# A change to a kernel

A Trainium2 kernel in Tile. Each change is traced through the code before it is run; then its result is given, and at the end why.

## The inputs

From the reference program:

~~~python
D_MODEL = 2048
BATCH = 1
SEQ = 256
DEPTH = 2
N_EVEN = (DEPTH + 1) // 2
N_ODD = DEPTH // 2
EPS = 1e-6
A_HEADS = 8
A_QK_DIM = 64
A_V_DIM = 2 * A_QK_DIM
A_QK_WIDTH = A_HEADS * 2 * A_QK_DIM
A_WIDTH = A_HEADS * A_V_DIM
ROPE_THETA = 500000.0
ROPE_DIM = A_QK_DIM // 4
Q_BLOCK = 128
B_GROUPS = 8
B_GROUP_DIM = 128
B_WIDTH = B_GROUPS * B_GROUP_DIM
B_CHUNK = 128
EVEN_IN = 2 * A_QK_WIDTH + A_WIDTH + 2 * B_WIDTH
EVEN_OUT = A_WIDTH + B_WIDTH
C_EXPAND = 128
C_HEADS = D_MODEL // C_EXPAND
C_DK = C_EXPAND
C_DV = D_MODEL // C_HEADS
C_WIDTH = C_HEADS * C_DK
C_CHUNK = 64
ODD_IN = 5 * C_WIDTH
FFN_HIDDEN = ((8 * D_MODEL // 3 + 255) // 256) * 256
kernel_name = "hybrid_diffattn_gmlp_hgrn2_encoder"
_first_inputs = setup_inputs
_narrow_inputs = setup_inputs
~~~

The reference program's inputs, by name, type and shape:

~~~text
x: float32 [1, 256, 2048]
mix_norm: float32 [2, 2048]
even_w_in: float32 [1, 2048, 5120]
even_w_out: float32 [1, 2048, 2048]
diff_lq1: float32 [1, 64]
diff_lk1: float32 [1, 64]
diff_lq2: float32 [1, 64]
diff_lk2: float32 [1, 64]
diff_subln: float32 [1, 128]
gmlp_ln_g: float32 [1, 1024]
gmlp_ln_b: float32 [1, 1024]
gmlp_w_s: float32 [1, 8, 128, 128]
gmlp_b_s: float32 [1, 8, 128]
hgrn_w_in: float32 [1, 2048, 10240]
hgrn_w_out: float32 [1, 2048, 2048]
hgrn_lower_bounds: float32 [2, 2, 2048]
hgrn_g_norm: float32 [1, 2048]
ffn_norm: float32 [2, 2048]
ffn_w_gate: float32 [2, 2048, 5632]
ffn_w_up: float32 [2, 2048, 5632]
ffn_w_down: float32 [2, 5632, 2048]
final_norm: float32 [2048]
~~~

## The kernel

This version passes the check below.

~~~python
import math
from contextlib import ExitStack
import numpy as np
import concourse.bass as bass
import concourse.tile as tile
from concourse import mybir
from concourse.masks import make_identity
from concourse._compat import with_exitstack
F32 = mybir.dt.float32
F32R = mybir.dt.float32r
U8 = mybir.dt.uint8
BF16 = mybir.dt.bfloat16
AF = mybir.ActivationFunctionType
ALU = mybir.AluOpType
AX = mybir.AxisListType
PSUM = bass.MemoryType.PSUM
P = 128
S = 256
D = 2048
NB = 512
KG = 4
HID = 5632
HEADS_A = 8
HEADS_C = 16
EPS = 1e-6
LAM_INIT = 0.8 - 0.6 * math.exp(-0.3 * 0)
GELU_C = math.sqrt(2.0 / math.pi)
LEVELS = (1, 2, 4, 8, 16, 32, 64)
SM_MIX, SM_FFN, SM_GN, SM_LB, SM_BS, SM_SUB, SM_COS, SM_SIN = 0, 32, 64, 80, 144, 152, 153, 169
SM_N = 185
def _ap(base, offset, dims):
    return bass.AP(base.tensor, base.offset + offset, [list(base.ap[0])] + [list(d) for d in dims])
AHEAD = 400
ALIGN = 128
WLO_BUFS = 2
class Lazy:
    def __init__(self, makers=()):
        self.makers = list(makers)
        self.made = []
    def get(self, i):
        while len(self.made) <= i:
            self.made.append(self.makers[len(self.made)]())
        return self.made[i]
class Groups:
    def __init__(self, halves):
        self.halves = halves
    def get(self, i):
        return self.halves.get(2 * i + 1)
@with_exitstack
def trunk(ctx: ExitStack, tc: tile.TileContext, ins, out):
    nc = tc.nc
    const = ctx.enter_context(tc.tile_pool(name="const", bufs=1))
    small = ctx.enter_context(tc.tile_pool(name="small", bufs=4))
    align = ctx.enter_context(tc.tile_pool(name="align", bufs=1))
    align.tile([P, ALIGN // 4], F32, name="pad")
    wpool = ctx.enter_context(tc.tile_pool(name="wpool", bufs=3))
    hpool = ctx.enter_context(tc.tile_pool(name="hpool", bufs=4))
    xpool = ctx.enter_context(tc.tile_pool(name="xpool", bufs=4))
    tmp = ctx.enter_context(tc.tile_pool(name="tmp", bufs=3))
    psum = {}
    psum_scope = ExitStack()
    def banks(name, **counts):
        psum_scope.close()
        psum.clear()
        for tag, n in counts.items():
            psum[tag] = psum_scope.enter_context(
                tc.tile_pool(name=f"ps_{tag}_{name}", bufs=n, space=PSUM, reuse_waits="tile"))
    def bank(tag, shape, name):
        return psum[tag].tile(shape, F32, tag=tag, name=name)
    ctx.callback(lambda: psum_scope.close())
    banks("e", tr=2, sc=2, mm=4)
    sm = const.tile([P, SM_N], F32, name="sm")
    nc.scalar.dma_start(sm, ins["smalls"])
    ident = const.tile([P, P], F32, name="ident")
    make_identity(nc, ident)
    mhalf = const.tile([P, 4], F32, name="mhalf")
    nc.gpsimd.memset(mhalf, -0.5)
    warm = const.tile([P, 4], F32, name="warm")
    nc.scalar.activation(warm, mhalf, AF.Exp)
    marks = {}
    pieces = []
    def tick():
        while pieces:
            try:
                next(pieces[0])
                return
            except StopIteration:
                pieces.pop(0)
    def finish_pieces():
        while pieces:
            tick()
    def stream(w, nbs, kgs, xs, name, after=None, fine=False, by_block=False, ahead=True):
        pss = [[bank("mm", [P, NB], f"{name}{nb}_ps{b}") for b in range(2)] for nb in nbs]
        last = len(kgs) - 1
        held = []
        xs.get(0)
        for i, kg, nb, ps in [(i, kg, nb, ps) for i, kg in enumerate(kgs) for nb, ps in zip(nbs, pss)]:
            raw = wpool.tile([P, KG, NB], F32, tag="raw", name=f"{name}_raw{i}")
            whi = wpool.tile([P, KG, NB], F32R, tag="whi", name=f"{name}_whi{i}")
            wlo = wpool.tile([P, KG, NB], F32R, tag="wlo", name=f"{name}_wlo{i}", bufs=WLO_BUFS)
            step = 1 if fine and i == 0 else KG
            for k in range(0, KG, step):
                d = slice(k, k + step)
                nc.sync.dma_start(raw[:, d], w[nb, kg, :, d])
                with ExitStack() as order:
                    if not fine:
                        order.enter_context(tc.high_priority(offset=AHEAD))
                    elif i == 0 and k > 0:
                        order.enter_context(tc.issue_after(marks["act"]))
                        order.enter_context(tc.issue_after(marks["dve"]))
                    nc.scalar.copy(whi[:, d], raw[:, d])
                    nc.vector.tensor_tensor(wlo[:, d], raw[:, d], whi[:, d].bitcast(F32), op=ALU.subtract)
            if ahead and i < last:
                xs.get(i + 1)
            held.append((i, xs.get(i), whi, wlo))
            if by_block and i == last - 1:
                continue
            order = [(g, k, b) for g in held for k in range(KG) for b in range(2)]
            if by_block and i == last:
                order = [(g, k, b) for b in range(2) for g in held for k in range(KG)]
            held = []
            for n, ((j, (xh, xl), hi, lo), k, b) in enumerate(order):
                sl = slice(b * P, (b + 1) * P)
                first = j == 0 and k == 0
                end = j == last and k == KG - 1
                nc.tensor.matmul(ps[b], xh[:, k, sl], hi[:, k, :], start=first, stop=False)
                nc.tensor.matmul(ps[b], xh[:, k, sl], lo[:, k, :], start=False, stop=False)
                nc.tensor.matmul(ps[b], xl[:, k, sl], hi[:, k, :], start=False, stop=end)
                if n == KG - 1:
                    if after is not None:
                        after(nb, i, False)
                    tick()
            if after is not None:
                after(nb, i, True)
            tick()
        return pss
    def at_end(f):
        return lambda nb, i, end: f(i) if end else None
    def sumsq(t, ss, col, name):
        for b in range(2):
            junk = tmp.tile([P, NB], BF16, tag="junk", name=f"{name}_j{b}", bufs=2)
            nc.scalar.activation(junk, t[:, b, :], AF.Square, accum_out=ss[:, b, col:col + 1])
    def rsqrt(ms, n, name):
        r = small.tile([P, n], F32, tag="rstd", name=f"{name}_rstd")
        nc.gpsimd.tensor_tensor(r, ms, mhalf[:, :n], op=ALU.pow)
        return r
    def rsqrt_mean(total, n, width, name):
        ms = small.tile([P, width], F32, tag="ms", name=f"{name}_ms")
        nc.vector.tensor_scalar(ms, total, 1.0 / n, EPS, op0=ALU.mult, op1=ALU.add)
        return rsqrt(ms, width, name)
    def halves_T(src, pool, tag, name, gains=None):
        xt = []
        def half(h):
            if not xt:
                xt.append(pool.tile([P, 2, KG, S], F32R, tag=tag, name=f"{name}_x"))
            xh, xl = xt[0][:, 0], xt[0][:, 1]
            tp = bank("tr", [P, 2, S], f"{name}_tp{h}")
            for c in range(2):
                f0 = (h * 2 + c) * P
                for b in range(2):
                    nc.tensor.transpose(tp[:, c, b * P:(b + 1) * P], src[:, b, f0:f0 + P], ident)
            if gains is None:
                d = slice(h * 2, h * 2 + 2)
                nc.scalar.copy(xh[:, d, :], tp)
                nc.vector.tensor_tensor(xl[:, d, :], tp, xh[:, d, :].bitcast(F32), op=ALU.subtract)
            else:
                for c in range(2):
                    k = h * 2 + c
                    g = gains[k]
                    marks["act"] = nc.scalar.activation(xh[:, k, :], tp[:, c, :], AF.Copy, scale=g).ins
                    marks["dve"] = nc.vector.scalar_tensor_tensor(
                        out=xl[:, k, :], in0=tp[:, c, :], scalar=g, in1=xh[:, k, :].bitcast(F32),
                        op0=ALU.mult, op1=ALU.subtract).ins
            return xh, xl
        return [lambda: half(0), lambda: half(1)]
    def to_T(*args):
        a, b = halves_T(*args)
        a()
        return b()
    def gain_cols(base, nb):
        return [sm[:, base + nb * 4 + c:base + nb * 4 + c + 1] for c in range(4)]
    def mean_square(tiles, name):
        ss = small.tile([P, 2, 4], F32, tag="ss", name=f"{name}_ss")
        r = []
        def add(nb):
            sumsq(tiles[nb], ss, nb, f"{name}_{nb}")
            if nb == 3:
                tot = small.tile([P, 2], F32, tag="tot", name=f"{name}_tot")
                nc.vector.tensor_reduce(tot, ss, axis=AX.X, op=ALU.add)
                r.append(rsqrt_mean(tot, D, 2, name))
        return add, r
    h = []
    def norm(base, name, load=False):
        state = []
        def make(nb, half):
            if half == 0:
                if load:
                    t = hpool.tile([P, 2, NB], F32, tag="h", name=f"h{nb}")
                    for c in range(4) if nb == 0 else (slice(0, NB),):
                        f = slice(c * P, (c + 1) * P) if nb == 0 else c
                        q = nc.scalar if nb == 0 and c % 2 else nc.sync
                        q.dma_start(t[:, :, f], ins["x"][:, nb * NB + f.start:nb * NB + f.stop].rearrange("(b p) f -> p b f", p=P))
                    h.append(t)
                if nb == 0:
                    state.extend(mean_square(h, name))
                parts[nb] = halves_T(h[nb], xpool, "xT", f"{name}{nb}", gain_cols(base, nb))
            x = parts[nb][half]()
            if half == 1 and not load:
                state[0](nb)
            return x
        parts = {}
        xs = Lazy([lambda nb=nb, half=half: make(nb, half) for nb in range(4) for half in range(2)])
        def squares(nb, i, end):
            if not end:
                return
            with tc.issue_after(marks["act"]):
                state[0](i)
        return xs, lambda: state[1][0], squares
    ALLK = [0, 1, 2, 3]
    def residual(nb, pd):
        for b in range(2):
            nc.vector.tensor_tensor(h[nb][:, b, :], pd[b], h[nb][:, b, :], op=ALU.add)
    P1, P2, P3, P4, P5, P6, P7 = range(7)
    PAIRS = "NSNSNSNN"
    def gate_up(l, j, xs, combos, fx, name, plain, after):
        pattern = "N" * 8 if plain else PAIRS
        bk = [bank("mm", [P, NB], f"{name}_ps{i}") for i in range(4 if plain else 7)]
        uses = {"S": [P1, P2, P3, P6, P7, P4, P5], "N": [0, 1, 2, 3] if plain else [P2, P4, P5, P3]}
        seen, final = set(), {b: p for p in range(8) for b in uses[pattern[p]]}
        def product(b, p, x, w, end):
            (xh, xl), (hi, lo) = x, w
            nc.tensor.matmul(bk[b], xh, hi, start=b not in seen, stop=False)
            nc.tensor.matmul(bk[b], xh, lo, start=False, stop=False)
            nc.tensor.matmul(bk[b], xl, hi, start=False, stop=end and final[b] == p)
            seen.add(b)
        for p in range(8):
            raw = wpool.tile([P, 4, NB], F32, tag="raw", name=f"{name}_raw{p}")
            whi = wpool.tile([P, 4, NB], F32R, tag="whi", name=f"{name}_whi{p}")
            wlo = wpool.tile([P, 4, NB], F32R, tag="wlo", name=f"{name}_wlo{p}", bufs=WLO_BUFS)
            nc.sync.dma_start(raw, ins["w_gu"][l][j, p])
            fast = pattern[p] == "S"
            with tc.high_priority(offset=AHEAD):
                d = slice(0, 3 if fast else 4)
                nc.scalar.copy(whi[:, d], raw[:, d])
                if fast:
                    t = fx.tile([P, 4, NB], F32, tag="t", name=f"{name}_t{p}")
                    thi = fx.tile([P, 4, NB], F32R, tag="thi", name=f"{name}_thi{p}")
                    tlo = fx.tile([P, 4, NB], F32R, tag="tlo", name=f"{name}_tlo{p}")
                    nc.vector.tensor_tensor(t[:, 0:2], raw[:, 0:3:2], raw[:, 3:4].broadcast_to([P, 2, NB]), op=ALU.add)
                    nc.vector.tensor_tensor(t[:, 2], t[:, 0], raw[:, 2], op=ALU.add)
                    nc.vector.tensor_tensor(t[:, 3], t[:, 2], raw[:, 1], op=ALU.add)
                    nc.scalar.copy(thi, t)
                nc.vector.tensor_tensor(wlo[:, d], raw[:, d], whi[:, d].bitcast(F32), op=ALU.subtract)
                if fast:
                    nc.vector.tensor_tensor(tlo, t, thi.bitcast(F32), op=ALU.subtract)
            xs.get(min(p + 1, 7))
            xh, xl = xs.get(p)
            k0 = p % 2 * 2
            def x(c, b):
                s = slice(b * P, (b + 1) * P)
                return xh[:, k0 + c, s], xl[:, k0 + c, s]
            def w(i):
                return whi[:, i], wlo[:, i]
            if plain:
                for b, c, i in ((0, 0, 0), (0, 1, 1), (1, 0, 0), (1, 1, 1), (2, 0, 3), (2, 1, 2), (3, 0, 3), (3, 1, 2)):
                    product(b, p, x(c, b % 2), w(i), c == 1)
                    if (b, c) == (1, 1):
                        tick()
            elif fast:
                def sums(i):
                    return combos[p][0][:, i], combos[p][1][:, i]
                def tw(i):
                    return thi[:, i], tlo[:, i]
                product(P1, p, x(0, 0), w(0), True)
                product(P2, p, x(1, 0), w(1), True)
                product(P3, p, sums(2), w(2), True)
                product(P6, p, sums(1), tw(2), True)
                product(P7, p, sums(3), tw(1), True)
                product(P4, p, x(1, 1), tw(3), True)
                product(P5, p, sums(0), tw(0), True)
            else:
                for c in range(2):
                    product(P2, p, x(c, 0), w(c), c == 1)
                for c in range(2):
                    product(P4, p, x(c, 1), w(c), c == 1)
                for c in range(2):
                    product(P5, p, x(c, 1), w(3 - c), c == 1)
                for c in range(2):
                    product(P3, p, (combos[p][0][:, c], combos[p][1][:, c]), w(3 - c), c == 1)
            after(p, bk)
            tick()
        return bk
    def make_combos(xs, cp, combos, name):
        for p in range(8):
            xh, xl = xs.get(p)
            xt = _ap(xh, 0, [[KG * S, 2], [S, KG], [1, S]]).bitcast(F32)
            k0 = p % 2 * 2
            n = 4 if PAIRS[p] == "S" else 2
            c = [cp.tile([P, n, P], F32R, tag=f"c{p}{i}", name=f"{name}_c{p}{i}", bufs=1) for i in range(2)]
            parts = tmp.tile([P, 2, n, P], F32, tag="hh", name=f"{name}_cp{p}", bufs=2)
            def x(k, b):
                return xt[:, :, k0 + k, b * P:(b + 1) * P]
            if n == 4:
                nc.vector.tensor_tensor(parts[:, :, 0], x(0, 1), x(1, 1), op=ALU.subtract)
                nc.vector.tensor_tensor(parts[:, :, 1], parts[:, :, 0], x(0, 0), op=ALU.subtract)
                nc.vector.tensor_tensor(parts[:, :, 2], parts[:, :, 1], x(1, 0), op=ALU.add)
                nc.vector.tensor_tensor(parts[:, :, 3], x(0, 0), x(0, 1), op=ALU.subtract)
            else:
                for k in range(2):
                    nc.vector.tensor_tensor(parts[:, :, k], x(k, 0), x(k, 1), op=ALU.subtract)
            nc.vector.tensor_tensor(parts[:, 0], parts[:, 0], parts[:, 1], op=ALU.add)
            nc.scalar.copy(c[0], parts[:, 0])
            nc.vector.tensor_tensor(c[1], parts[:, 0], c[0].bitcast(F32), op=ALU.subtract)
            combos.append(c)
            yield
    def ffn(l, xs, rstd, following):
        with tc.tile_pool(name=f"hT{l}", bufs=3, reuse_waits="tile") as hp:
            scope = ExitStack()
            fx = scope.enter_context(tc.tile_pool(name=f"fx{l}", bufs=1, reuse_waits="tile"))
            combos = []
            def r(b):
                return rstd()[:, b:b + 1]
            def silu(g, src, b, n):
                sg = fx.tile([P, NB], F32, tag="u", name=f"{n}_s{b}", bufs=3)
                nc.scalar.activation(sg, src, AF.Sigmoid, scale=r(b))
                nc.vector.scalar_tensor_tensor(out=g, in0=src, scalar=r(b), in1=sg, op0=ALU.mult, op1=ALU.mult)
            def gated(out, src, b, g):
                nc.vector.scalar_tensor_tensor(out=out, in0=src, scalar=r(b), in1=g, op0=ALU.mult, op1=ALU.mult)
            for blocks in (range(0, 2), range(2, 5), range(5, 8), range(8, 11)):
                halves = Lazy()
                for j in blocks:
                    n = f"f{l}_{j}"
                    plain = j == 0
                    if plain:
                        pieces.append(make_combos(xs, fx, combos, f"x{l}"))
                    elif j == 1:
                        finish_pieces()
                    early = {}
                    gs = [tmp.tile([P, NB], F32, tag="sg", name=f"{n}_g{b}", bufs=2) for b in range(2)]
                    def after(p, bk):
                        if p in (1, 3) and halves.makers:
                            halves.get(len(halves.makers) - (2 if p == 1 else 1))
                        if not plain and p == PAIRS.rindex("S"):
                            with tc.high_priority(offset=2 * AHEAD):
                                u1, u2, u3 = [fx.tile([P, NB], F32, tag="u", name=f"{n}_u{i}", bufs=3) for i in range(3)]
                                nc.scalar.copy(u1, bk[P1])
                                nc.vector.tensor_tensor(u2, bk[P6], u1, op=ALU.add)
                                nc.vector.tensor_tensor(u3, bk[P7], u2, op=ALU.add)
                                early["u"] = u1, u2, u3
                    bk = gate_up(l, j, xs, combos, fx, n, plain, after)
                    hh = tmp.tile([P, 2, NB], F32, tag="hh", name=f"{n}_hh", bufs=2)
                    with tc.high_priority(offset=2 * AHEAD):
                        if plain:
                            for b in range(2):
                                silu(gs[b], bk[b], b, n)
                                gated(hh[:, b], bk[2 + b], b, gs[b])
                        else:
                            u1, u2, u3 = early["u"]
                            nc.vector.tensor_tensor(gs[0], bk[P2], u1, op=ALU.add)
                            nc.vector.tensor_tensor(gs[1], bk[P4], u3, op=ALU.add)
                            nc.vector.tensor_tensor(hh[:, 0], bk[P5], u2, op=ALU.subtract)
                            nc.vector.tensor_tensor(hh[:, 1], bk[P5], u3, op=ALU.subtract)
                            nc.vector.tensor_tensor(hh[:, 0], bk[P3], hh[:, 0], op=ALU.add)
                            for b in range(2):
                                silu(gs[b], gs[b], b, n)
                            for b in range(2):
                                gated(hh[:, b], hh[:, b], b, gs[b])
                    halves.makers.extend(halves_T(hh, hp, "hT", f"{n}T"))
                last = blocks[0] == 8
                if last:
                    scope.close()
                    if l == 1:
                        final_tiles(scope)
                end = len(blocks) - 1
                def late(nb, i, done):
                    if (nb, i, done) == (0, 0, True):
                        halves.get(2 * end)
                    if (nb, i, done) == (1, 0, False):
                        halves.get(2 * end + 1)
                def finish(nb, pd):
                    if last and l == 1:
                        final_block(nb, pd)
                    else:
                        residual(nb, pd)
                name = f"f{l}d{blocks[0]}_"
                hts = Groups(halves)
                for nb, pd in enumerate(stream(ins["w_down"][l], [0, 1], list(blocks), hts, name, after=late, ahead=False)):
                    finish(nb, pd)
                for nb in (2, 3):
                    [pd] = stream(ins["w_down"][l], [nb], list(blocks), hts, name, after=following if last else None,
                                  by_block=last and l == 1 and nb == 3)
                    finish(nb, pd)
            scope.close()
    xs, rstd, squares = norm(SM_MIX, "e", load=True)
    even = ExitStack()
    ep = even.enter_context(tc.tile_pool(name="even", bufs=6, reuse_waits="tile"))
    cos = sm[:, SM_COS:SM_COS + 16].rearrange("p (b o d) -> p b o d", b=2, o=1).broadcast_to([P, 2, 8, 8])
    sin = sm[:, SM_SIN:SM_SIN + 16].rearrange("p (b o d) -> p b o d", b=2, o=1).broadcast_to([P, 2, 8, 8])
    def proj(nb, name, **kw):
        [ps] = stream(ins["even_w_in"], [nb], ALLK, Groups(xs), f"e_{name}", **kw)
        t = ep.tile([P, 2, NB], F32, tag="tok", name=f"e_{name}t")
        return ps, t
    def plain(nb, name, **kw):
        ps, t = proj(nb, name, **kw)
        for b in range(2):
            nc.vector.tensor_scalar(t[:, b, :], ps[b], rstd()[:, b:b + 1], None, op0=ALU.mult)
        return t
    def roped(nb, name, **kw):
        t = plain(nb, name, **kw)
        v = t.rearrange("p b (g d) -> p b g d", d=64)
        x1, x2 = v[:, :, :, 0:8], v[:, :, :, 8:16]
        r = [ep.tile([P, 2, 8, 8], F32, tag=f"rope{i}", name=f"e_{name}r{i}", bufs=1) for i in range(4)]
        nc.gpsimd.tensor_tensor(r[0], x1, cos, op=ALU.mult)
        nc.gpsimd.tensor_tensor(r[1], x2, sin, op=ALU.mult)
        nc.gpsimd.tensor_tensor(r[2], x2, cos, op=ALU.mult)
        nc.gpsimd.tensor_tensor(r[3], x1, sin, op=ALU.mult)
        nc.gpsimd.tensor_tensor(x1, r[0], r[1], op=ALU.subtract)
        nc.gpsimd.tensor_tensor(x2, r[2], r[3], op=ALU.add)
        return t
    def gelu(nb, name, **kw):
        ps, t = proj(nb, name, **kw)
        for b in range(2):
            yh = ep.tile([P, NB], F32, tag="yh", name=f"e_{name}yh{b}", bufs=2)
            nc.vector.tensor_scalar(yh, ps[b], rstd()[:, b:b + 1], 0.5, op0=ALU.mult, op1=ALU.mult)
            w = ep.tile([P, NB], F32, tag="gw", name=f"e_{name}w{b}", bufs=2)
            nc.scalar.activation(w, yh, AF.Square, scale=2.0)
            nc.vector.tensor_scalar(w, w, 0.044715, 1.0, op0=ALU.mult, op1=ALU.add)
            nc.vector.tensor_tensor(w, w, yh, op=ALU.mult)
            nc.scalar.activation(w, w, AF.Tanh, scale=2.0 * GELU_C)
            nc.vector.scalar_tensor_tensor(out=t[:, b, :], in0=w, scalar=1.0, in1=yh, op0=ALU.add, op1=ALU.mult)
        return t
    def attention(half, qt, kt, vt, o):
        qks, es, aTs = {}, {}, {}
        def cols(hh):
            return slice(hh * P, (hh + 1) * P)
        def t1(hh):
            n = f"a{half}_{hh}"
            tp = bank("tr", [P, 2, S], f"{n}_tp")
            for i, t in enumerate((qt, kt)):
                for b in range(2):
                    nc.tensor.transpose(tp[:, i, b * P:(b + 1) * P], t[:, b, cols(hh)], ident)
            hi = ep.tile([P, 2, S], F32R, tag="qkh", name=f"{n}_qkh", bufs=1)
            lo = ep.tile([P, 2, S], F32R, tag="qkl", name=f"{n}_qkl", bufs=1)
            nc.scalar.copy(hi, tp)
            nc.vector.tensor_tensor(lo, tp, hi.bitcast(F32), op=ALU.subtract)
            qks[hh] = (hi, lo)
        def s(hh):
            n = f"a{half}_{hh}"
            hi, lo = qks[hh]
            nz = small.tile([P, 2, 2], F32, tag="mx", name=f"{n}_nz")
            zs = small.tile([P, 2, 2], F32, tag="zs", name=f"{n}_zs")
            scs = [bank("sc", [P, 2, S], f"{n}_sc{c}") for c in range(2)]
            e2 = []
            for c in range(2):
                rows = slice(c * 64, (c + 1) * 64)
                for qb in range(2):
                    q = slice(qb * P, (qb + 1) * P)
                    nc.tensor.matmul(scs[c][:, qb, :], hi[rows, 0, q], hi[rows, 1, :], start=True, stop=False)
                    nc.tensor.matmul(scs[c][:, qb, :], hi[rows, 0, q], lo[rows, 1, :], start=False, stop=False)
                    nc.tensor.matmul(scs[c][:, qb, :], lo[rows, 0, q], hi[rows, 1, :], start=False, stop=True)
            for c in range(2):
                nc.vector.tensor_reduce(nz[:, c], scs[c], axis=AX.X, op=ALU.max)
                nc.vector.tensor_scalar(nz[:, c], nz[:, c], -0.125, None, op0=ALU.mult)
                e = ep.tile([P, 2, S], F32, tag="e", name=f"{n}_e{c}", bufs=3)
                for qb in range(2):
                    nc.scalar.activation(e[:, qb, :], scs[c][:, qb, :], AF.Exp, bias=nz[:, c, qb:qb + 1],
                                         scale=0.125, accum_out=zs[:, c, qb:qb + 1])
                e2.append(e)
            nc.vector.reciprocal(zs, zs)
            nc.vector.tensor_scalar(zs[:, 1], zs[:, 1], neglam, None, op0=ALU.mult)
            a = e2[0]
            for qb in range(2):
                nc.vector.tensor_scalar(a[:, qb, :], a[:, qb, :], zs[:, 0, qb:qb + 1], None, op0=ALU.mult)
                nc.vector.scalar_tensor_tensor(out=a[:, qb, :], in0=e2[1][:, qb, :], scalar=zs[:, 1, qb:qb + 1],
                                               in1=a[:, qb, :], op0=ALU.mult, op1=ALU.add)
            es[hh] = a
        def t2(hh):
            n = f"a{half}_{hh}"
            tp2 = bank("tr", [P, 2, S], f"{n}_tp2")
            for qb in range(2):
                for kc in range(2):
                    nc.tensor.transpose(tp2[:, kc, qb * P:(qb + 1) * P], es[hh][:, qb, kc * P:(kc + 1) * P], ident)
            aTs[hh] = ep.tile([P, 2, S], F32, tag="aT", name=f"{n}_aT", bufs=2)
            nc.scalar.copy(aTs[hh], tp2)
        def v(hh):
            n = f"a{half}_{hh}"
            av = bank("sc", [P, 2, P], f"{n}_av")
            for qb in range(2):
                for kc in range(2):
                    nc.tensor.matmul(av[:, qb, :], aTs[hh][:, kc, qb * P:(qb + 1) * P], vt[:, kc, cols(hh)],
                                     start=kc == 0, stop=kc == 1)
            ss = small.tile([P, 2], F32, tag="ss2", name=f"{n}_ss")
            for qb in range(2):
                junk = tmp.tile([P, P], BF16, tag="junk", name=f"{n}_j{qb}", bufs=2)
                nc.scalar.activation(junk, av[:, qb, :], AF.Square, accum_out=ss[:, qb:qb + 1])
            r = rsqrt_mean(ss, P, 2, n)
            nc.vector.tensor_tensor(o[:, :, cols(hh)], av, r.unsqueeze(2).broadcast_to([P, 2, P]), op=ALU.mult)
        for step in ([(t1, 0)], [(s, 0)], [(t1, 1)], [(t2, 0)], [(s, 1)], [(v, 0), (t1, 2)], [(t2, 1)], [(s, 2)],
                     [(v, 1), (t1, 3)], [(t2, 2)], [(s, 3)], [(v, 2)], [(t2, 3)], [(v, 3)]):
            for f, hh in step:
                f(hh)
            yield
    o = []
    neglam = subg = None
    for half in range(2):
        qt = roped(half, f"q{half}", **(dict(fine=True, after=squares) if half == 0 else {}))
        if half == 0:
            lamv = ep.tile([P, 4, 64], F32, tag="lamv", name="lamv", bufs=1)
            nc.sync.dma_start(lamv, ins["lam_vecs"].rearrange("(o a) d -> o a d", o=1).broadcast_to([P, 4, 64]))
            lamp = ep.tile([P, 2, 64], F32, tag="lamp", name="lamp", bufs=1)
            nc.vector.tensor_tensor(lamp, lamv[:, 0::2, :], lamv[:, 1::2, :], op=ALU.mult)
            lams = const.tile([P, 2], F32, name="lams")
            nc.vector.tensor_reduce(lams, lamp, axis=AX.X, op=ALU.add)
            lame = const.tile([P, 2], F32, name="lame")
            nc.scalar.activation(lame, lams, AF.Exp)
            neglam = const.tile([P, 1], F32, name="neglam")
            nc.vector.tensor_tensor(neglam, lame[:, 1:2], lame[:, 0:1], op=ALU.subtract)
            nc.vector.tensor_scalar(neglam, neglam, -LAM_INIT, None, op0=ALU.add)
            subg = const.tile([P, 1], F32, name="subg")
            nc.vector.tensor_scalar(subg, sm[:, SM_SUB:SM_SUB + 1], 1.0 - LAM_INIT, None, op0=ALU.mult)
            wsT = ep.tile([P, 8, P], F32, tag="wsT", name="wsT", bufs=1)
            nc.sync.dma_start(wsT, ins["w_sT"])
            lng = ep.tile([P, 1024], F32, tag="lng", name="lng", bufs=1)
            nc.sync.dma_start(lng, ins["ln_g"].rearrange("(o f) -> o f", o=1).broadcast_to([P, 1024]))
            lnb = ep.tile([P, 1024], F32, tag="lnb", name="lnb", bufs=1)
            nc.sync.dma_start(lnb, ins["ln_b"].rearrange("(o f) -> o f", o=1).broadcast_to([P, 1024]))
        kt = roped(2 + half, f"k{half}")
        vt = plain(4 + half, f"v{half}")
        finish_pieces()
        ot = ep.tile([P, 2, NB], F32, tag="o", name=f"oa{half}", bufs=4)
        o.append(ot)
        pieces.append(attention(half, qt, kt, vt, ot))
    vb = [gelu(8 + half, f"b{half}") for half in range(2)]
    for b in range(2):
        st = small.tile([P, 2, 6], F32, tag="bn", name=f"bn{b}")
        for half in range(2):
            nc.vector.bn_stats(st[:, half, :], vb[half][:, b, :])
        mv = small.tile([P, 2], F32, tag="mv", name=f"mv{b}")
        nc.vector.bn_aggr(mv, st)
        r = small.tile([P, 1], F32, tag="lnr", name=f"lnr{b}")
        nc.vector.tensor_scalar(r, mv[:, 1:2], EPS, None, op0=ALU.add)
        nc.gpsimd.tensor_tensor(r, r, mhalf[:, 0:1], op=ALU.pow)
        for half in range(2):
            v = vb[half][:, b, :]
            f = slice(half * NB, (half + 1) * NB)
            nc.vector.tensor_scalar(v, v, mv[:, 0:1], r, op0=ALU.subtract, op1=ALU.mult)
            nc.gpsimd.tensor_tensor(v, v, lng[:, f], op=ALU.mult)
            nc.gpsimd.tensor_tensor(v, v, lnb[:, f], op=ALU.add)
    def spatial(half, u, ob, later=0):
        for _ in range(later):
            yield
        for gp in range(2):
            sv = bank("sc", [P, 2, 2, P], f"sv{half}_{gp}")
            for gi in range(2):
                g = half * 4 + gp * 2 + gi
                c = slice((gp * 2 + gi) * P, (gp * 2 + gi + 1) * P)
                nc.tensor.matmul(sv[:, gi], wsT[:, g, :], vb[half][:, :, c], start=True, stop=True)
            for gi in range(2):
                g = half * 4 + gp * 2 + gi
                c = slice((gp * 2 + gi) * P, (gp * 2 + gi + 1) * P)
                nc.vector.scalar_tensor_tensor(out=ob[:, :, c], in0=sv[:, gi], scalar=sm[:, SM_BS + g:SM_BS + g + 1],
                                               in1=u[:, :, c], op0=ALU.add, op1=ALU.mult)
            yield
    for half in range(2):
        o.append(ep.tile([P, 2, NB], F32, tag="o", name=f"ob{half}", bufs=4))
    xo = Lazy([lambda i=i: to_T(o[i], xpool, "xT", f"eo{i}", [subg[:, 0:1]] * 4 if i < 2 else None) for i in range(4)])
    u = gelu(6, "u0")
    finish_pieces()
    pieces.append(spatial(0, u, o[2], later=2))
    def early(i):
        if i == 2:
            finish_pieces()
        if i < 3:
            xo.get(i)
    u = gelu(7, "u1", after=at_end(early))
    for _ in spatial(1, u, o[3]):
        pass
    xs, rstd, _ = norm(SM_FFN, "f0")
    for nb in range(4):
        [pd] = stream(ins["even_w_out"], [nb], ALLK, xo, "eout",
                      after=at_end(lambda i: i < 3 and xs.get(2 * i + 1)) if nb == 3 else None)
        if nb == 0:
            even.close()
        residual(nb, pd)
    xs1, rstd1, _ = norm(SM_MIX + 16, "c")
    banks("f0", tr=1, mm=7)
    def following(nb, i, end):
        at = {(2, 0, True): 0, (2, 1, False): 1, (2, 1, True): 2, (2, 2, False): 3, (3, 0, True): 4, (3, 1, True): 5}
        if (nb, i, end) in at:
            xs1.get(at[nb, i, end])
    ffn(0, xs, rstd, following)
    xs, rstd = xs1, rstd1
    banks("c", tr=2, sc=2, mm=4)
    odd = ExitStack()
    op = odd.enter_context(tc.tile_pool(name="odd", bufs=2, reuse_waits="tile"))
    def proj_c(nb, name, **kw):
        return stream(ins["hgrn_w_in"], [nb], ALLK, Groups(xs), f"c_{name}", **kw)[0]
    def gated(ps, t, times_x):
        for b in range(2):
            r = rstd()[:, b:b + 1]
            nc.scalar.activation(t[:, b, :], ps[b], AF.Sigmoid, scale=r)
            if times_x:
                nc.vector.scalar_tensor_tensor(out=t[:, b, :], in0=ps[b], scalar=r, in1=t[:, b, :],
                                               op0=ALU.mult, op1=ALU.mult)
    def scan_pair(pair, qt, ft, vt, o):
        n = f"s{pair}"
        hc = (pair % 2) * 2
        qs = op.tile([P, 2, S], F32, tag="qs", name=f"{n}_qs", bufs=1)
        F = op.tile([P, 2, 2, S], F32, tag="F", name=f"{n}_F")
        Q = op.tile([P, 2, 2, S], F32, tag="Q", name=f"{n}_Q")
        K = op.tile([P, 2, 2, S], F32, tag="K", name=f"{n}_K")
        kd = op.tile([P, 2, S], F32, tag="kd", name=f"{n}_kd", bufs=1)
        A = op.tile([P, 2, 2, S], F32, tag="A", name=f"{n}_A")
        def transposed(t, name):
            tp = bank("tr", [P, 2, S], f"{n}_{name}")
            for i in range(2):
                for b in range(2):
                    nc.tensor.transpose(tp[:, i, b * P:(b + 1) * P], t[:, b, (hc + i) * P:(hc + i + 1) * P], ident)
            return tp
        nc.scalar.copy(qs, transposed(qt, "tq"))
        for d in (1, 0):
            tp = transposed(ft[1 - d], f"tf{d}")
            for i in range(2):
                hd = pair * 2 + i
                nc.vector.tensor_scalar(F[:, d, i, :], tp[:, i, :], omlb[:, 1 - d, hd:hd + 1], lb[:, 1 - d, hd:hd + 1],
                                        op0=ALU.mult, op1=ALU.add)
            nc.vector.tensor_scalar(K[:, 1 - d], F[:, d], -1.0, 1.0, op0=ALU.mult, op1=ALU.add)
        nc.vector.tensor_tensor(Q, qs.unsqueeze(1).broadcast_to([P, 2, 2, S]), F, op=ALU.mult)
        nc.vector.tensor_tensor(kd, K[:, 0], K[:, 1], op=ALU.add)
        yield
        yield
        def scores(name, stat, mov):
            sc = bank("sc", [P, 2, 2, P], f"{n}_{name}")
            for i in range(2):
                for b in range(2):
                    nc.tensor.matmul(sc[:, i, b, :], stat(i, b), mov(i, b), start=True, stop=True)
            return sc
        def mask(j):
            return masks[:, j, :].unsqueeze(1).unsqueeze(1).broadcast_to([P, 2, 2, P])
        diag = _ap(A, 0, [[512, 2], [384, 2], [1, P]])
        sc = scores("ld", lambda i, b: kd[:, i, b * P:(b + 1) * P], lambda i, b: qs[:, i, b * P:(b + 1) * P])
        nc.vector.tensor_copy(diag, sc)
        yield
        L = S
        for m in LEVELS:
            npair = P // (2 * m)
            dims = [[2 * m, S // m], [2 * S + m, 2], [1, m]]
            def comb(X, i, b):
                return _ap(X, i * S + b * P, [[2 * m, npair], [2 * S + m, 2], [1, m]])
            kc = op.tile([P, 2, S], F32, tag="kc", name=f"{n}_kc{m}")
            nc.scalar.copy(kc, _ap(K, 0, dims))
            if m == 1:
                qc = tmp.tile([P, 2, S], F32, tag="sg", name=f"{n}_qc", bufs=2)
                nc.scalar.copy(qc, _ap(Q, 0, dims))
            sc = scores(f"l{m}", lambda i, b: kc[:, i, b * P:(b + 1) * P],
                        lambda i, b: qc[:, i, b * P:(b + 1) * P] if m == 1 else comb(Q, i, b))
            for X, t_off, t_dir in ((K, 2 * L + 1, -2 * L - 1), (Q, 1, 2 * L - 1)):
                by = _ap(F, t_off, [[2, L], [t_dir, 2], [0, m]])
                nc.vector.tensor_tensor(_ap(X, 0, dims), _ap(X, 0, dims), by, op=ALU.mult)
            if m < 64:
                nc.vector.tensor_tensor(_ap(F, 0, [[1, 2 * L]]), _ap(F, 0, [[2, 2 * L]]), _ap(F, 1, [[2, 2 * L]]), op=ALU.mult)
                L //= 2
            nc.vector.copy_predicated(diag, mask(LEVELS.index(m)), sc)
            yield
        sc = scores("lx", lambda i, b: K[:, b, i, b * P:(b + 1) * P], lambda i, b: Q[:, 1 - b, i, (1 - b) * P:(2 - b) * P])
        nc.scalar.copy(_ap(A, P, [[512, 2], [P, 2], [1, P]]), sc)
        yield
        av = bank("sc", [P, 2, 2, P], f"{n}_av")
        for i in range(2):
            for b in range(2):
                for s in range(2):
                    nc.tensor.matmul(av[:, b, i, :], A[:, i, s, b * P:(b + 1) * P], vt[:, s, (hc + i) * P:(hc + i + 1) * P],
                                     start=s == 0, stop=s == 1)
        nc.scalar.copy(o[:, :, hc * P:(hc + 2) * P].rearrange("p b (h d) -> p b h d", h=2), av)
    def scan(hg, qt, ft, vt, ot):
        a, b = [scan_pair(hg * 2 + pr, qt, ft, vt, ot) for pr in range(2)]
        for _ in range(2):
            next(a)
            yield
        active = [b, a]
        while active:
            for g in list(active):
                if next(g, "done") == "done":
                    active.remove(g)
                yield
        add_o[0](hg)
    masks = lb = omlb = None
    add_o = []
    o = []
    for hg in range(4):
        ps = proj_c(12 + hg, f"i{hg}")
        vt = op.tile([P, 2, NB], F32, tag="v", name=f"v{hg}")
        for b in range(2):
            nc.scalar.activation(vt[:, b, :], ps[b], AF.Copy, scale=rstd()[:, b:b + 1])
        if hg == 0:
            mraw = op.tile([P, 8, P], F32, tag="Q", name="mraw")
            nc.scalar.dma_start(mraw[:, 0:7], ins["masks"])
            masks = op.tile([P, 8, P], U8, tag="masks", name="masks", bufs=1)
            nc.gpsimd.tensor_copy(masks[:, 0:7], mraw[:, 0:7])
            lraw = sm[:, SM_LB:SM_LB + 64].rearrange("p (d l h) -> p d l h", d=2, l=2)
            lmx = const.tile([P, 2, 16], F32, name="lmx")
            nc.vector.tensor_tensor(lmx, lraw[:, :, 0], lraw[:, :, 1], op=ALU.max)
            lex = const.tile([P, 2, 2, 16], F32, name="lex")
            for l in range(2):
                nc.vector.tensor_tensor(lex[:, :, l], lraw[:, :, l], lmx, op=ALU.subtract)
            nc.scalar.activation(lex, lex, AF.Exp)
            lsum = const.tile([P, 2, 16], F32, name="lsum")
            nc.vector.tensor_tensor(lsum, lex[:, :, 0], lex[:, :, 1], op=ALU.add)
            nc.vector.reciprocal(lsum, lsum)
            for l in range(2):
                nc.vector.tensor_tensor(lex[:, :, l], lex[:, :, l], lsum, op=ALU.mult)
            lb = const.tile([P, 2, 16], F32, name="lb")
            nc.vector.tensor_tensor(lb, lex[:, :, 0], lex[:, :, 1], op=ALU.add)
            nc.vector.tensor_tensor(lb, lb, lex[:, :, 0], op=ALU.subtract)
            omlb = const.tile([P, 2, 16], F32, name="omlb")
            nc.vector.tensor_scalar(omlb, lb, -1.0, 1.0, op0=ALU.mult, op1=ALU.add)
        qt = op.tile([P, 2, NB], F32, tag="q", name=f"q{hg}", bufs=1)
        gated(proj_c(hg, f"q{hg}"), qt, True)
        ft = []
        for d in range(2):
            ps = proj_c(4 + 4 * d + hg, f"f{d}{hg}")
            t = op.tile([P, 2, NB], F32, tag=f"f{d}", name=f"f{d}_{hg}", bufs=1)
            if d == 0:
                finish_pieces()
            gated(ps, t, False)
            ft.append(t)
        ot = op.tile([P, 2, NB], F32, tag="o", name=f"o{hg}", bufs=4)
        o.append(ot)
        if hg == 0:
            add_o.extend(mean_square(o, "o"))
        pieces.append(scan(hg, qt, ft, vt, ot))
    xo = Lazy()
    gts = []
    def early(i):
        if i < 3:
            xo.get(i)
    for nb in range(4):
        ps = proj_c(16 + nb, f"g{nb}", after=at_end(early) if nb == 3 else None)
        gt = tmp.tile([P, 2, NB], F32, tag="hh", name=f"g{nb}t", bufs=2)
        gated(ps, gt, True)
        if nb == 3:
            finish_pieces()
        nc.vector.tensor_tensor(o[nb], gt, o[nb], op=ALU.mult)
        xo.makers.append(lambda nb=nb: to_T(o[nb], xpool, "xT", f"co{nb}", gain_cols(SM_GN, nb)))
    ro = add_o[1][0]
    xs, rstd, _ = norm(SM_FFN + 16, "f1")
    for nb in range(4):
        [pd] = stream(ins["hgrn_w_out"], [nb], ALLK, xo, "cout",
                      after=at_end(lambda i: i < 3 and xs.get(2 * i + 1)) if nb == 3 else None)
        if nb == 0:
            odd.close()
        for b in range(2):
            nc.vector.scalar_tensor_tensor(out=h[nb][:, b, :], in0=pd[b], scalar=ro[:, b:b + 1], in1=h[nb][:, b, :],
                                           op0=ALU.mult, op1=ALU.add)
    banks("f1", tr=1, mm=7)
    def final_tiles(scope):
        nonlocal fn, fo, fss, pre
        fp = scope.enter_context(tc.tile_pool(name="fin", bufs=1, reuse_waits="tile"))
        fn = fp.tile([P, D], F32, name="fn")
        nc.scalar.dma_start(fn, ins["final_norm"].rearrange("(o f) -> o f", o=1).broadcast_to([P, D]))
        fo = fp.tile([P, 2, D], F32, name="fo")
        fss = fp.tile([P, 2, 4], F32, name="fss")
        pre = fp.tile([P, 2], F32, name="pre")
    fn = fo = fss = pre = None
    def final_block(nb, pd):
        f = slice(nb * NB, (nb + 1) * NB)
        if nb < 3:
            residual(nb, pd)
            sumsq(h[nb], fss, nb, f"fin_{nb}")
            for b in range(2):
                nc.gpsimd.tensor_tensor(fo[:, b, f], h[nb][:, b, :], fn[:, f], op=ALU.mult)
            if nb == 2:
                nc.vector.tensor_reduce(pre, fss[:, :, 0:3], axis=AX.X, op=ALU.add)
                nc.vector.tensor_scalar(pre, pre, 1.0 / D, EPS, op0=ALU.mult, op1=ALU.add)
            return
        for b in range(2):
            t = h[nb][:, b, :]
            nc.vector.tensor_tensor(t, pd[b], t, op=ALU.add)
            junk = tmp.tile([P, NB], BF16, tag="junk", name=f"fin_3_j{b}", bufs=2)
            nc.scalar.activation(junk, t, AF.Square, accum_out=fss[:, b, 3:4])
            ms = small.tile([P, 1], F32, tag="ms", name=f"fin_ms{b}")
            nc.vector.scalar_tensor_tensor(out=ms, in0=fss[:, b, 3:4], scalar=1.0 / D, in1=pre[:, b:b + 1],
                                           op0=ALU.mult, op1=ALU.add)
            r = rsqrt(ms, 1, f"fin{b}")
            nc.vector.tensor_scalar(fo[:, b, 0:NB], fo[:, b, 0:NB], r, None, op0=ALU.mult)
            nc.scalar.activation(fo[:, b, NB:2 * NB], fo[:, b, NB:2 * NB], AF.Copy, scale=r)
            nc.sync.dma_start(out[b * P:(b + 1) * P, 0:2 * NB], fo[:, b, 0:2 * NB])
            nc.vector.scalar_tensor_tensor(out=fo[:, b, f], in0=t, scalar=r, in1=fn[:, f], op0=ALU.mult, op1=ALU.mult)
            nc.scalar.activation(fo[:, b, 2 * NB:3 * NB], fo[:, b, 2 * NB:3 * NB], AF.Copy, scale=r)
            nc.sync.dma_start(out[b * P:(b + 1) * P, 2 * NB:], fo[:, b, 2 * NB:])
    ffn(1, xs, rstd, None)
def _blocks(w):
    k, n = w.shape
    return np.ascontiguousarray(w.reshape(k // (P * KG), KG, P, n // NB, NB).transpose(3, 0, 2, 1, 4))
def _pairs(gate, up):
    k, n = gate.shape
    g, u = [w.reshape(k // (2 * P), 2, P, n // NB, NB).transpose(3, 0, 2, 1, 4) for w in (gate, up)]
    return np.ascontiguousarray(np.concatenate([g, u[:, :, :, ::-1]], axis=3))
def _cols(a):
    a = np.asarray(a)
    a = a.reshape(-1, a.shape[-1] // P, P)
    return a.transpose(2, 0, 1).reshape(P, -1)
def _rope_tables():
    half = 8
    inv = np.float32(500000.0) ** (-np.arange(half, dtype=np.float32) / np.float32(half))
    ang = np.arange(S, dtype=np.float32)[:, None] * inv.astype(np.float32)[None, :]
    def lay(t):
        return t.astype(np.float32).reshape(2, P, half).transpose(1, 0, 2).reshape(P, 2 * half)
    return lay(np.cos(ang)), lay(np.sin(ang))
def _masks():
    i = np.arange(P)
    out = np.zeros((P, 7, P), np.float32)
    for j, m in enumerate(LEVELS):
        out[:, j] = (i[:, None] // (2 * m) == i[None, :] // (2 * m)) & (i[:, None] // m != i[None, :] // m)
    return out
def _arrays(i):
    i = {k: np.asarray(v) for k, v in i.items()}
    cos, sin = _rope_tables()
    smalls = np.concatenate([
        _cols(i["mix_norm"]), _cols(i["ffn_norm"]), _cols(i["hgrn_g_norm"]), _cols(i["hgrn_lower_bounds"]),
        _cols(i["gmlp_b_s"][0]), _cols(i["diff_subln"]), cos, sin], axis=1)
    assert smalls.shape == (P, SM_N)
    a = {
        "x": np.ascontiguousarray(i["x"][0]),
        "smalls": np.ascontiguousarray(smalls),
        "lam_vecs": np.concatenate([i["diff_lq1"], i["diff_lk1"], i["diff_lq2"], i["diff_lk2"]], axis=0),
        "w_sT": np.ascontiguousarray(i["gmlp_w_s"][0].transpose(2, 0, 1)),
        "ln_g": np.ascontiguousarray(i["gmlp_ln_g"][0]),
        "ln_b": np.ascontiguousarray(i["gmlp_ln_b"][0]),
        "masks": _masks(),
        "final_norm": np.ascontiguousarray(i["final_norm"]),
        "even_w_in": _blocks(i["even_w_in"][0]),
        "even_w_out": _blocks(i["even_w_out"][0]),
        "hgrn_w_in": _blocks(i["hgrn_w_in"][0]),
        "hgrn_w_out": _blocks(i["hgrn_w_out"][0]),
    }
    for l in range(2):
        a[f"w_down{l}"] = _blocks(i["ffn_w_down"][l])
        a[f"w_gu{l}"] = _pairs(i["ffn_w_gate"][l], i["ffn_w_up"][l])
    return a
def kernel(**inputs):
    import concourse.bacc as bacc
    from concourse.bass_utils import run_bass_kernel_spmd
    nc = bacc.Bacc("TRN2", target_bir_lowering=False, num_devices=1)
    arrays = _arrays(inputs)
    ins = {k: nc.dram_tensor(f"in_{k}", a.shape, mybir.dt.from_np(a.dtype), kind="ExternalInput").ap()
           for k, a in arrays.items()}
    for k in ("gu", "down"):
        ins[f"w_{k}"] = [ins[f"w_{k}{l}"] for l in range(2)]
    out = nc.dram_tensor("out_0", (S, D), F32, kind="ExternalOutput").ap()
    with tile.TileContext(nc) as tc:
        trunk(tc, ins, out)
    r = run_bass_kernel_spmd(nc, [{f"in_{k}": a for k, a in arrays.items()}], core_ids=[0])
    return r.results[0]["out_0"].reshape(1, S, D)
~~~

## The check

Each version is built for the chip and then run in the instruction-level simulator with its race detector on. The run must end, and the outputs must be finite and agree with the reference within bounds. A version can fail by a data race, a semaphore race, a deadlock, NaN or inf, wrong values, a read of memory that it has not written, or a refusal by the build. The simulator fills memory that was never written with NaN and refuses most reads of bytes that still belong to an earlier tile. Tile gives a tile its slot at its first write; tiles of one tag take their slots in the order in which the code first writes them, while other ready work may be reordered; a deadlock over slots is found when the kernel is built. The race detector takes semaphore waits and drains, with what follows from them, as order. Queue order serves between TensorE's matmuls and transposes, except in the row-tile case below; on another engine it does not order a compute instruction's write after an earlier compute instruction's read, whatever the distance. It also counts as data races, when nothing orders them, two engines on one PSUM bank and 32-partition quadrant, reads included; two matmuls from different row tiles of one tiling mode into one bank and quadrant; and two Pool instructions in which different Q7 cores both read or both write the same 16 partitions, the cores being counted from each operand's start partition. A wait on an engine's compute instruction covers its earlier compute instructions. Most reads of SBUF or PSUM bytes last written under another tensor's name are refused, padding included.

## Change 1, to the kernel above

~~~diff
--- before.py
+++ after.py
@@ -15,6 +15,7 @@
 AX = mybir.AxisListType
 PSUM = bass.MemoryType.PSUM
 P = 128
+H = P // 2
 S = 256
 D = 2048
 NB = 512
@@ -643,24 +644,36 @@
         yield
         L = S
         for m in LEVELS:
-            npair = P // (2 * m)
             dims = [[2 * m, S // m], [2 * S + m, 2], [1, m]]
-            def comb(X, i, b):
-                return _ap(X, i * S + b * P, [[2 * m, npair], [2 * S + m, 2], [1, m]])
+            def comb(X, i, t0):
+                if m == H:
+                    return _ap(X, i * S + t0 + (2 * S if t0 % P else 0), [[1, m]])
+                return _ap(X, i * S + t0, [[2 * m, H // (2 * m)], [2 * S + m, 2], [1, m]])
             kc = op.tile([P, 2, S], F32, tag="kc", name=f"{n}_kc{m}")
             nc.scalar.copy(kc, _ap(K, 0, dims))
             if m == 1:
                 qc = tmp.tile([P, 2, S], F32, tag="sg", name=f"{n}_qc", bufs=2)
                 nc.scalar.copy(qc, _ap(Q, 0, dims))
-            sc = scores(f"l{m}", lambda i, b: kc[:, i, b * P:(b + 1) * P],
-                        lambda i, b: qc[:, i, b * P:(b + 1) * P] if m == 1 else comb(Q, i, b))
+            sc = bank("sc", [P, 2, 2, P], f"{n}_l{m}")
+            for i in range(2):
+                for b in range(2):
+                    for half in range(2):
+                        s0 = half * H
+                        t0 = H - s0 if m == H else s0
+                        q = qc[:, i, b * P + t0:b * P + t0 + H] if m == 1 else comb(Q, i, b * P + t0)
+                        nc.tensor.matmul(sc[s0:s0 + H, i, b, t0:t0 + H], kc[:, i, b * P + s0:b * P + s0 + H], q,
+                                         start=True, stop=True)
             for X, t_off, t_dir in ((K, 2 * L + 1, -2 * L - 1), (Q, 1, 2 * L - 1)):
                 by = _ap(F, t_off, [[2, L], [t_dir, 2], [0, m]])
                 nc.vector.tensor_tensor(_ap(X, 0, dims), _ap(X, 0, dims), by, op=ALU.mult)
             if m < 64:
                 nc.vector.tensor_tensor(_ap(F, 0, [[1, 2 * L]]), _ap(F, 0, [[2, 2 * L]]), _ap(F, 1, [[2, 2 * L]]), op=ALU.mult)
                 L //= 2
-            nc.vector.copy_predicated(diag, mask(LEVELS.index(m)), sc)
+            for half in range(2):
+                rows = slice(half * H, half * H + H)
+                t0 = H - half * H if m == H else half * H
+                cols = slice(t0, t0 + H)
+                nc.vector.copy_predicated(diag[rows, :, :, cols], mask(LEVELS.index(m))[rows, :, :, cols], sc[rows, :, :, cols])
             yield
         sc = scores("lx", lambda i, b: K[:, b, i, b * P:(b + 1) * P], lambda i, b: Q[:, 1 - b, i, (1 - b) * P:(2 - b) * P])
         nc.scalar.copy(_ap(A, P, [[512, 2], [P, 2], [1, P]]), sc)
~~~

### Trace

1. Hunks in order.
- Hunk 1 adds `H = 64`.
- Hunk 2a rewrites `comb` to return 64 columns from token `t0`, with a special case for `m == 64`.
- Hunk 2b replaces four 128×128 score matmuls per level by eight with 64 output partitions and 64 columns, into `sc[s0:s0+H, i, b, t0:t0+H]`. The tile is still tag "sc", shape [128,2,2,128] fp32, one 2 KiB bank.
- Hunk 2c replaces one `copy_predicated` by two on 64×64 quarters of `diag`, `mask` and `sc`.
- No pool, tag or buffer count changes, so no space sum is needed.

2. Does `H` collide with another name? The kernel uses `h`, `hh`, `HID` and `HEADS_*`, and no `H`. The new loop variables `half`, `rows`, `cols`, `q`, `s0`, `t0`, `i`, `b` are locals of `scan_pair`. The later `scores("lx", lambda i, b: ...)` binds its own `i, b`, and the `av` loop reassigns both. `mask(j)` uses none of them.

3. Layout of Q and K. Both are [P, 2(d), 2(i), S], so d steps 512 and i steps 256. `dims = [[2m, S//m], [2S+m, 2], [1, m]]` gives 512 elements. Position 2m·a + m·e + r reads offset 2m·a + (512+m)·e + r. Token t of head i therefore comes from d=0 when its m-block is even and from d=1 when it is odd. `kc[:, i, t]` and `qc[:, i, t]` are in token order. The old `comb` gave the same order for 128 tokens.

4. Is the new `comb` the matching half for m<64? It has `H//(2m)` pairs of 2m tokens from offset i·256+t0.
- m=2: 16×2×2 = 64 columns.
- m=8: 4×2×8 = 64.
- m=32: 1×2×32 = 64. For i=1, b=1, half=1 the offset is 256+192 = 448, reading 448..479 (d=0) and 992..1023 (d=1). The last element is 1023 of 1024.
- `t0` is a multiple of 64 and hence of 2m, so parity is preserved.
- For m=1, `qc[:, i, b*P+t0 : +64]` is a plain slice of the tile filled by `nc.scalar.copy(qc, ...)`.

5. The case m=64. The old `comb` had dims [[128,1],[576,2],[1,64]]: tokens 0..63 from d=0 and tokens 64..127 from offset 576.., which is d=1. In the new form the argument is `b*P + t0`.
- half=0: s0=0, t0=64. The argument is 64 or 192, `t0 % P` is 64, and the offset is i·256+b·128+64+512, the d=1 piece.
- half=1: s0=64, t0=0. The argument is 0 or 128, the remainder is 0, and the d=0 piece is read.
- Largest offset: 256+192+512 = 960, up to 1023.
Both pieces equal the old columns.

6. Do the quarters cover the mask? `_masks` is true where `s//(2m) == t//(2m)` and `s//m != t//m`.
- For m≤32, 2m divides 64, so s and t lie in the same 64-half. These are quarters (0,0) and (1,1), which is `t0 = s0`.
- For m=64, 2m = 128, so the first term always holds and s//64 ≠ t//64. These are quarters (0,1) and (1,0), which is `t0 = H - s0`.
Every true element lies in a computed quarter. The skipped quarters of `diag` were left unchanged before as well, and `nc.vector.tensor_copy(diag, sc)` wrote all of `diag` first. Values are unchanged.

7. Does the copy read unwritten PSUM? The matmul writes rows s0..s0+63 and columns t0..t0+63 for all four (i,b). The copy uses `rows = slice(half*H, half*H+H)` and `t0 = H - half*H if m == H else half*H`.
- m=1, half=0: rows 0..63, cols 0..63.
- m=1, half=1: rows 64..127, cols 64..127.
- m=64, half=0: rows 0..63, cols 64..127.
- m=64, half=1: rows 64..127, cols 0..63.
Each region equals what the matmuls wrote under this tile's name. The other quarters keep an earlier tile's bytes, and no instruction reads `sc` there.

8. Written-bits. Each matmul has `start=True, stop=True`. The Trainium skill, "PSUM — Partial Sum Buffer", states that a first matmul clears bits and not data, over the bank on the quadrants it writes. Nothing accumulates in `sc`, so the earlier quarters keep their data. Later users of the slot (`scores`, and `av` with `start=s == 0`) each open with a start and finish their group before the next one begins, so leftover bits do not reach them.

9. Are the matmuls legal? `kc[:, i, ...]` is the stationary operand, 128 partitions × 64 columns. The moving operand is 128 partitions × 64 elements in SBUF, with at most three free dims. The output starts at partition 0 or 64. The Trainium skill, "TensorE: Matmul & The Clock Gate", ties the column tile to the output's start partition at 0/32/64/96 and the row tile to the input's start partition. Here the row start is 0 with K=128, and the column start is 0 or 64. The output byte offset is (i·256+b·128+t0)·4, ending at most at 2048, within one bank. How the builder derives the tile position for an fp32 output at partition 64 is not printed.

10. Do the new matmuls race in the bank? The detector counts matmuls from different row tiles of one tiling mode into one bank and quadrant, when nothing orders them. All eight use input partitions 0..127, one row tile, and the two halves write quadrants 0–1 and 2–3. Queue order serves between them. The neighbours on TensorE include the `stream` matmuls into "mm" banks, the transposes into "tr" banks and the other generator's `sc` slot, which are different live tiles and therefore different banks.

11. TensorE against VectorE on `sc`. All eight matmuls are traced before either copy. Half=0's copy depends on the writes to quadrants 0–1, the last being (i=1, b=1, half=0). The final matmul writes quadrants 2–3, which differ from the quadrants that copy reads, and Tile serialises same-bank pairs of two engines within a tensor. Slot reuse with `sc=2` waits on the tile's release, which depends on both copies.

12. Reads of Q against its update. `nc.vector.tensor_tensor(_ap(X, 0, dims), ...)` overwrites Q and K after the matmuls. For m≥2 the matmuls read `comb(Q, ...)` through the same tensor, so Tile records the write-after-read as before, now over eight readers. These matmuls read K only through `kc`. No wait-carrying block was removed: the old copy's dependencies pass to the two new ones.

13. Are the copies legal? `diag` is built by `_ap(A, 0, [[512,2],[384,2],[1,P]])`, keeping A's partition dim first. Slicing rows and columns yields [64,2,2,64]. The highest offset is 512+384+127 = 1023 of 1024. The mask slice keeps its zero strides, with shape [64,2,2,64] in uint8. One input is in PSUM. The Trainium skill, "VectorE: DVE Perf Modes", says the back end refuses `CopyPredicated` when its SBUF inputs start on different partitions. Here `diag`, mask and `sc` all start at 0 or all at 64. The two copies write disjoint partitions of A.

14. Weighing. Indices, coverage and values match the old code at every level from 1 to 64, and no fault is found. The riskiest new access is the read `sc[rows, :, :, cols]` of a half-written PSUM tile. It is closed by `t0 = H - half * H if m == H else half * H`, which equals the matmul's `t0 = H - s0 if m == H else s0`. The residual risk is a build refusal of the 64-partition fp32 matmul at partition 64, which the printed lines give no ground for. The version is expected to pass.

Verdict before the run: it passes the check (chance of passing: 85 in 100).

### Result

The version passed the check. It also gave the right result on a Trainium2 chip.

## Why change 1 passed

A near version read memory that it had not written, or went out of bounds:

~~~text
RuntimeError: Attempt to read data for psum tensor s0_l1_8334 (id: 250) accessed memory that's potentially conflicting with
  - f0d8_0_ps1_7144 (line 70, id: 216)
~~~

From that version to this one:

~~~diff
--- before.py
+++ after.py
@@ -670,5 +670,9 @@
                 nc.vector.tensor_tensor(_ap(F, 0, [[1, 2 * L]]), _ap(F, 0, [[2, 2 * L]]), _ap(F, 1, [[2, 2 * L]]), op=ALU.mult)
                 L //= 2
-            nc.vector.copy_predicated(diag, mask(LEVELS.index(m)), sc)
+            for half in range(2):
+                rows = slice(half * H, half * H + H)
+                t0 = H - half * H if m == H else half * H
+                cols = slice(t0, t0 + H)
+                nc.vector.copy_predicated(diag[rows, :, :, cols], mask(LEVELS.index(m))[rows, :, :, cols], sc[rows, :, :, cols])
             yield
         sc = scores("lx", lambda i, b: K[:, b, i, b * P:(b + 1) * P], lambda i, b: Q[:, 1 - b, i, (1 - b) * P:(2 - b) * P])
~~~

The risk was a read of PSUM bytes that the tile never wrote. The new matmuls fill `sc[s0:s0 + H, i, b, t0:t0 + H]`, two 64×64 quarters of each 128×128 block, so half of the 2 KiB bank keeps older bytes. The copies stay inside the written part: `t0 = H - half * H if m == H else half * H` equals the matmul's `t0 = H - s0 if m == H else s0`, and `rows` is `s0..s0+63`. `_masks` is false in the skipped quarters, so `diag` loses nothing.

The near version kept `nc.vector.copy_predicated(diag, mask(LEVELS.index(m)), sc)`, which names the whole tile. At m=1 that includes rows 0..63 × columns 64..127 and rows 64..127 × columns 0..63. The message names `s0_l1`, pair 0 at the first level, and `f0d8_0_ps1`, a `bank("mm", ...)` tile of the last down projection in `ffn(0, ...)`, which held those bytes before `banks("c", ...)`. The reading instruction is not named, but this copy is the one difference.

The rule is stated in the check, and the message applies it: most reads of bytes last written under another tensor's name are refused, this copy's among them, and the false mask did not excuse it. In the original kernel `scores` wrote all 128×128 elements of each block, which protected the same line. The near version on a chip: not run.

The trace in hindsight. Step 7 decided it: it matched the copies' rows and columns to the matmuls' for m=1 and m=64, the mismatch that stopped the near version. Step 6 closed the values. Step 9 left open how the builder places an fp32 output starting at partition 64; the build, the check and the chip run settle that it is accepted and gives the right result. Steps 12 and 13 rested on unprinted behaviour, the dependency tracking of `_ap` operands and the slicing of a hand-built `diag`; the pass bears out both for this kernel.

To carry over. When matmuls are narrowed to write part of a PSUM tile, check that every reader of that tile is narrowed to the same partitions and columns. This includes a `copy_predicated` whose mask is false on the rest, since the simulator refuses bytes still held under an earlier tile's name.
